# A change to a kernel

A Trainium2 kernel in Tile for eight cores. Each change is traced through the code before it is run; then its result is given, and at the end why.

## The inputs

From the reference program:

~~~python
D_MODEL = 1024
BATCH = 1
SEQ = 256
DEPTH = 1
CHUNK = 64
Q_BLOCK = 128
HG_HEADS = 8
HG_DK = 128
HG_DV = D_MODEL // HG_HEADS
HG_KW = HG_HEADS * HG_DK
HG_VW = HG_HEADS * HG_DV
FOX_HEADS = 8
FOX_DH = 128
FOX_W = FOX_HEADS * FOX_DH
MEM_LEN = 256
MEM_HEADS = 4
MEM_DH = D_MODEL // MEM_HEADS
D_FF = 2816
N_BRANCH = 2
EPS = 1e-6
IN_SPLITS = [HG_KW, HG_KW, HG_VW, HG_VW, FOX_W, FOX_W, FOX_W, FOX_HEADS, N_BRANCH * D_MODEL]
IN_COLS = sum(IN_SPLITS)
IN_OFFSETS = list(np.cumsum(IN_SPLITS)[:-1])
kernel_name = "hgrn2_fox_macaron_sandwich_hybrid"
_drawn_inputs = setup_float32
def setup_float32(seed: int = 0) -> dict:
    key = jax.random.key(0)
    ks = iter(jax.random.split(key, 40))
    f32 = jnp.float32
    def w(shape, fan_in):
        return jax.random.normal(next(ks), shape, f32) * (fan_in ** -0.5)
    def gain(shape):
        return 1.0 + 0.05 * jax.random.normal(next(ks), shape, f32)
    L, D = DEPTH, D_MODEL
    return {
        "x": jax.random.normal(next(ks), (BATCH, SEQ, D), f32),
        "mem": jax.random.normal(next(ks), (BATCH, MEM_LEN, D), f32),
        "ffn1_pre_g": gain((L, D)),
        "ffn1_w_in": w((L, D, 2 * D_FF), D),
        "ffn1_w_down": w((L, D_FF, D), D_FF),
        "ffn1_post_g": gain((L, D)),
        "mix_pre_g": gain((L, D)),
        "w_in": w((L, D, IN_COLS), D),
        "hg_lb_logits": 0.5 * jax.random.normal(next(ks), (L + 1, HG_HEADS, HG_DK), f32),
        "hg_norm_g": gain((L, HG_VW)),
        "fox_f_bias": 1.0 + 0.5 * jax.random.normal(next(ks), (L, FOX_HEADS), f32),
        "w_branch_a": w((L, HG_VW, D), HG_VW),
        "w_branch_b": w((L, FOX_W, D), FOX_W),
        "b_gate": 0.02 * jax.random.normal(next(ks), (L, N_BRANCH * D), f32),
        "w_out": w((L, D, D), D),
        "mix_post_g": gain((L, D)),
        "mem_pre_g": gain((L, D)),
        "mem_kv_g": gain((L, D)),
        "w_mq": w((L, D, D), D),
        "w_mkv": w((L, D, 2 * D), D),
        "w_mo": w((L, D, D), D),
        "mem_post_g": gain((L, D)),
        "ffn2_pre_g": gain((L, D)),
        "ffn2_w_in": w((L, D, 2 * D_FF), D),
        "ffn2_w_down": w((L, D_FF, D), D_FF),
        "ffn2_post_g": gain((L, D)),
    }
def setup_float32(seed=0):
    import zlib
    import numpy as np
    out = dict(_drawn_inputs(seed))
    spreads = {}
    factors = {'b_gate': 8.0, 'ffn2_pre_g': 2.951, 'ffn2_post_g': 4.199}
    for name, (base, spread) in spreads.items():
        noise = np.random.default_rng([zlib.crc32(name.encode()), seed]).standard_normal(out[name].shape)
        drawn = base * np.exp(spread * noise) if base else spread * noise
        out[name] = __import__('jax').numpy.asarray(drawn.astype(out[name].dtype))
    for name, factor in factors.items():
        out[name] = (out[name] * factor).astype(out[name].dtype)
    return out
def setup_inputs():
    return {k: jnp.asarray(v).astype(jnp.bfloat16) for k, v in setup_float32(0).items()}
~~~

## The kernel

This version passes the check below. Parts that the changes do not touch are left out, as marked.

~~~python
from concourse import mybir, bass
AF = mybir.ActivationFunctionType
ALU = mybir.AluOpType
AX = mybir.AxisListType
ET = mybir.EngineType
F32 = mybir.dt.float32
BF = mybir.dt.bfloat16
I8 = mybir.dt.int8
G8 = [list(range(8))]
CORES = ("core_a", "core_b", "hbm")
EPS = 1e-6
NEG = -1.0e30
# ... lines 13 to 21 left out
def kernel(tc, ins, outs):
# ... lines 23 to 25 left out
    mm = nc.tensor.matmul
    act = nc.scalar.activation
    tt = nc.vector.tensor_tensor
    ts = nc.vector.tensor_scalar
    stt = nc.vector.scalar_tensor_tensor
    def own(n):
        return bass.ds(pid * n, n)
    with (
        tc.sbuf_pool(name="const", bufs=1) as cp,
        tc.sbuf_pool(name="wts", bufs=1) as wp,
        tc.sbuf_pool(name="work", bufs=1) as sp,
        tc.sbuf_pool(name="tmp", bufs=2) as tp,
        tc.psum_pool(name="pw", bufs=1) as pwp,
        tc.psum_pool(name="ps", bufs=7) as pp,
        tc.manual_schedule(engines={ET.PE, ET.Activation, ET.DVE, ET.Pool, ET.SP}),
    ):
        zer = cp.tile([128, 256], BF, name="zer")
        nc.vector.memset(zer[:], 0.0)
        warm_ps = pwp.tile([128, 512], F32, name="warm_ps")
        def warm(n):
            for _ in range(n):
                mm(warm_ps[:, 0:256], zer[:, 0:128], zer[:], start=True, stop=True)
        def psum(name):
            return pp.tile([128, 512], F32, name=name, tag="bank")
        def psum_b(name):
            return pp.tile([128, 1024], BF, name=name, tag="bank")
        def wt(name, shape, dt=F32, tag=None):
            return sp.tile(shape, dt, name=name, tag=tag or "t_" + name)
# ... lines 54 to 59 left out
        for kb in range(8):
            nc.sync.dma_start(out=w1[:, kb], in_=w1_src[kb, :, :, own(352)])
        m_in = [wt(f"m_in{t}", [128, 1024], BF) for t in range(2)]
        for t in range(2):
            nc.sync.dma_start(out=m_in[t][:], in_=ins["mem"][0, t * 128:(t + 1) * 128, :])
# ... lines 65 to 70 left out
        ident = cp.tile([128, 128], BF, name="ident")
        nc.vector.memset(ident[:], 1.0)
        nc.gpsimd.affine_select(out=ident[:], in_=ident[:], compare_op=ALU.is_equal, fill=0.0, base=0,
                                pattern=[[-1, 128]], channel_multiplier=1)
        g_pre = cp.tile([8, 128], BF, name="g_pre")
        nc.gpsimd.dma_start(out=g_pre[:], in_=ins["ffn1_pre_g"][0, :].rearrange("(b c) -> b c", c=128))
        gr = cp.tile([80, 128], BF, name="gr")
# ... lines 78 to 80 left out
        epst = cp.tile([128, 1], F32, name="epst")
        nc.vector.memset(epst[:], EPS)
        ones = cp.tile([128, 128], BF, name="ones")
        nc.vector.memset(ones[:], 1.0)
        ones_f = cp.tile([128, 256], F32, name="ones_f")
        nc.vector.memset(ones_f[:], 1.0)
        keep = [cp.tile([128, 256], I8, name=f"keep{i}") for i in range(2)]
        causal = cp.tile([128, 128], BF, name="causal")
        identf = cp.tile([128, 128], F32, name="identf")
        for i in range(2):
            nc.vector.memset(keep[i][:], 1.0)
        nc.vector.memset(causal[:], 0.0)
        for i in range(2):
            nc.gpsimd.affine_select(out=keep[i][:], in_=keep[i][:], compare_op=ALU.is_ge, fill=0.0, base=-128 * i,
                                    pattern=[[1, 256]], channel_multiplier=-1)
        nc.gpsimd.affine_select(out=causal[:], in_=causal[:], compare_op=ALU.is_ge, fill=NEG, base=0,
                                pattern=[[-1, 128]], channel_multiplier=1)
        nc.gpsimd.tensor_copy(identf[:], ident[:])
        pick = cp.tile([128, 32], F32, name="pick")
        nc.gpsimd.tensor_copy(pick[:], ident[:, 0:32])
        for q in range(1, 4):
            nc.gpsimd.tensor_tensor(pick[:], pick[:], ident[:, 32 * q:32 * q + 32], ALU.add)
        side = cp.tile([128, 8], F32, name="side")
# ... lines 104 to 111 left out
        fb_row = cp.tile([128, 1], BF, name="fb_row")
        nc.vector.memset(fb_row[:], 0.0)
        nc.sync.dma_start(out=fb_row[0:1, :], in_=ins["fox_f_bias"][0:1, bass.ds(pid, 1)])
        w_in = ins["w_in"][0]
        wx_t = wp.tile([128, 8, 8, 128], BF, name="wx", tag="w16")
        wx = wx_t[:, 0:7]
        def load_x(*gs):
            for g in gs:
                nc.sync.dma_start(out=wx[:, g], in_=w_in[:, 1024 * g:1024 * g + 1024].rearrange("(kb p) c -> p kb c", p=128)[:, :, own(128)])
        load_x(1, 0)
        wf = cp.tile([128, 8, 1], BF, name="wf")
        wg = wp.tile([128, 8, 256], BF, name="wg")
        wkv = wp.tile([128, 8, 256], BF, name="wkv")
        nc.sync.dma_start(out=wkv[:], in_=ins["w_mkv"][0].rearrange("(kb p) c -> p kb c", p=128)[:, :, own(256)])
        is_v = cp.tile([128, 1], F32, name="is_v")
        nc.sync.dma_start(out=is_v[:], in_=side[:, bass.ds(pid, 1)])
        wba = wp.tile([128, 1024], BF, name="wba")
        wbb = wp.tile([128, 1024], BF, name="wbb")
        def gate(ap):
            nc.gpsimd.memset(ap, 0.0)
# ... lines 132 to 138 stand in the diff
            gate(w[0:1, ks[0], 0:1])
            src = ins[name][0].rearrange("(kb p) d -> p kb d", p=128)
            for i in ks:
# ... lines 142 to 149 stand in the diff
            return load_sq("w_out", "wo", None, range(0, 6))
        def loads_3():
            wmq = load_sq("w_mq", "wmq")
            wmo = load_sq("w_mo", "w16")
            w2 = wp.tile([128, 8, 2, 352], BF, name="w2", tag="w_ffn")
# ... lines 155 to 158 left out
        def xbuf(name, f, tag=None):
            return (wt("s_" + name, [128, 8, f], BF, tag=tag), wt("r_" + name, [128, 8, f], BF))
# ... lines 161 to 164 left out
        a2a_g = xbuf("g", 64)
# ... lines 166 to 174 left out
        recvs = [p[1] for p in a2a_f1 + a2a_b + [a2a_a, a2a_g]] + h1_r + h2_r + [kv_r, o_rt]
        with tc.collective(replica_groups=G8, shared_outs=[r[:] for r in recvs], sems=len(recvs) + 5) as cc:
# ... lines 177 to 181 left out
            def send_each(pair):
                src, dst = pair
                sem = cc.sems[next(sem_i)]
                inc = cc.remote_dma_broadcast_einops(dst[:], src[:], remote_sem=sem, rearrange="R P S F -> S P R F")
                return lambda: cc.wait_inc(sem, inc, acquire=[dst[:]])
            def rstd_of(ss, name, n):
                l = tp.tile([128, n], F32, name=name + "_l", tag=f"l{n}")
                r = tp.tile([128, n], F32, name=name + "_r", tag=f"r{n}", bufs=4)
# ... lines 190 to 201 stand in the diff
                pss = [psum_b("tr") for _ in range(4)]
                for t in range(2):
                    if t == 1:
                        mid()
                    for b in range(8):
                        j = b % 2
                        nc.tensor.transpose(pss[b // 2][:, j * 256 + t * 128:j * 256 + t * 128 + 128],
                                            xn[t][:, b * 128:(b + 1) * 128], ident[:])
                end()
                for b2 in range(4):
                    ps = pss[b2]
                    if b2 % 2 == 0:
                        tt(hT[:, 2 * b2:2 * b2 + 2, :], ps[:, 0:512].rearrange("p (b r) -> p b r", b=2),
                           gain[:, 2 * b2:2 * b2 + 2].unsqueeze(2).to_broadcast([128, 2, 256]), ALU.mult)
                    else:
                        for j in range(2):
                            b = 2 * b2 + j
                            act(hT[:, b, :], ps[:, j * 256:(j + 1) * 256], AF.Copy, scale=gain[:, b:b + 1])
                return hT
            def gcol(i):
                return gt[:, 8 * i:8 * i + 8]
            def bc(g, n=8):
                return g.unsqueeze(2).to_broadcast([128, n, 32])
            def v3(ap, n=8):
                return ap.rearrange("p (b r) -> p b r", b=n)
            def rowbc(r, n=8):
                return r.unsqueeze(1).to_broadcast([128, n, 32])
            def hs(h):
                return slice(128 * h, 128 * h + 128)
            class Junction:
                def __init__(self, name, gp, gn, eng):
                    self.name, self.gp, self.gn = name, gp, gn
                    self.gpn = cp.tile([128, 8], F32, name=name + "_gpn")
                    eng.tensor_tensor(self.gpn[:], gp, gn, ALU.mult)
                    gp2 = cp.tile([128, 8], F32, name=name + "_gp2")
                    eng.tensor_tensor(gp2[:], gp, gp, ALU.mult)
                    self.G2 = wt(name + "_G2", [128, 8, 128], BF, tag="t_G2")
                    eng.tensor_copy(self.G2[:], gp2[:].unsqueeze(2).to_broadcast([128, 8, 128]))
                def prepare(self, x, sx, eng):
# ... lines 241 to 243 left out
                    eng.tensor_tensor(v3(self.xg[:]), v3(x[:]), bc(self.gp), ALU.mult)
                    eng.tensor_tensor(v3(self.xgn[:]), v3(x[:]), bc(self.gn), ALU.mult)
                def run(self, y, dst, send, fill):
# ... lines 247 to 251 left out
                    sy, ss = psum(n + "_sy"), psum(n + "_ss")
                    for h in range(2):
                        act(sq[:, hs(h)], y[h], AF.Square)
                        tt(p1[:, hs(h)], y[h], self.xg[:, hs(h)], ALU.mult)
                    for b in range(8):
                        mm(sy[:, 0:32], ones[:], sq[:, b * 32:(b + 1) * 32], start=b == 0, stop=b == 7)
                    for b in range(8):
                        mm(ss[:, 0:32], self.G2[:, b, :], sq[:, b * 32:(b + 1) * 32], start=b == 0, stop=b == 7)
                    for b in range(8):
                        mm(ss[:, 32:64], ones[:], p1[:, b * 32:(b + 1) * 32], start=b == 0, stop=b == 7)
                    fill()
                    l = tp.tile([128, 32], F32, name=n + "_l", tag="j_l")
                    sv = tp.tile([128, 32], F32, name=n + "_sv", tag="j_sv")
                    r1 = tp.tile([128, 32], F32, name=n + "_r1", tag="j_r1")
                    v = tp.tile([128, 32], F32, name=n + "_v", tag="j_v")
                    u = tp.tile([128, 32], F32, name=n + "_u", tag="j_u")
                    act(l[:], sy[:, 0:32], AF.Ln, bias=epst[:], scale=1.0 / 1024)
                    act(sv[:], l[:], AF.Exp, scale=0.5)
                    ts(v[:], sy[:, 0:32], 1.0 / 1024, EPS, ALU.mult, ALU.add)
                    tt(v3(gyn[:, hs(0)], 4), v3(y[0], 4), bc(self.gpn[:, 0:4], 4), ALU.mult)
                    tt(v[:], v[:], self.sx[:], ALU.mult)
                    tt(v3(gyn[:, hs(1)], 4), v3(y[1], 4), bc(self.gpn[:, 4:8], 4), ALU.mult)
                    tt(v[:], v[:], ss[:, 0:32], ALU.add)
                    tt(u[:], ss[:, 32:64], sv[:], ALU.mult)
                    stt(u[:], u[:], 2.0, v[:], ALU.mult, ALU.add)
                    l2_ = tp.tile([128, 32], F32, name=n + "_l2", tag="j_l2")
                    r2 = tp.tile([128, 32], F32, name=n + "_r2", tag="j_r2")
                    act(l2_[:], u[:], AF.Ln, scale=1.0 / 1024)
                    act(r2[:], l2_[:], AF.Exp, scale=-0.5)
                    act(r1[:], l[:], AF.Exp, scale=-0.5)
                    m1 = wt("j_m1", [128, 128])
                    nc.gpsimd.tensor_tensor(v3(m1[:], 4), v3(self.xgn[:, hs(1)], 4), rowbc(sv[:], 4), ALU.mult)
                    nc.gpsimd.tensor_tensor(m1[:], m1[:], gyn[:, hs(1)], ALU.add)
                    tt(v3(self.xgn[:, hs(0)], 4), v3(self.xgn[:, hs(0)], 4), rowbc(sv[:], 4), ALU.mult)
                    tt(gyn[:, hs(0)], gyn[:, hs(0)], self.xgn[:, hs(0)], ALU.add)
                    tt(v3(dst[:, hs(0)], 4), v3(gyn[:, hs(0)], 4), rowbc(r2[:], 4), ALU.mult)
                    ret = [send(0)] if send else None
                    tt(v3(dst[:, hs(1)], 4), v3(m1[:], 4), rowbc(r2[:], 4), ALU.mult)
                    if send:
                        ret.append(send(1))
                    for h in range(2):
                        tt(v3(gy[:, hs(h)], 4), v3(y[h], 4), bc(self.gp[:, 4 * h:4 * h + 4], 4), ALU.mult)
                    def residual():
                        xn = tp.tile([128, 256], F32, name=n + "_x", tag="xres")
                        sx2 = wt(n + "_sx", [128, 32])
                        nc.gpsimd.tensor_tensor(v3(gy[:]), v3(gy[:]), rowbc(r1[:]), ALU.mult)
                        nc.gpsimd.tensor_tensor(xn[:], self.x[:], gy[:], ALU.add)
# ... lines 299 to 302 left out
            def ffn_up(rhs, w, name, waits):
                nj = [128, 128, 96]
                gu = [psum(f"{name}_gu{j}") for j in range(3)]
# ... lines 306 to 308 left out
                for i, ks in enumerate(halves):
                    if waits:
                        waits[i]()
                    for j in range(3):
                        for kb in ks:
                            for g in range(2):
                                mm(gu[j][0:nj[j], g * 256:(g + 1) * 256], w[:, kb, g, j * 128:j * 128 + nj[j]], rhs(kb),
                                   start=kb == 0 and g == 0, stop=kb == 7, skip_group_check=True)
                for j in range(3):
                    n = nj[j]
                    sl = tp.tile([128, 256], F32, name="sl", tag="sl")
                    act(sl[0:n], gu[j][0:n, 0:256], AF.Silu)
                    tt(ac[0:n, j, :], sl[0:n], gu[j][0:n, 256:512], ALU.mult)
                nc.scalar.preload_act_table_set(TAB_LN)
                return ac
            def ffn_down(ac, wd, pairs, name, mid=None):
                nj = [128, 128, 96]
                waits = []
                for h in range(2):
                    s, _ = pairs[h]
                    pss = [psum(f"{name}_d") for _ in range(2)]
                    for js in ((0, 1), (2,)) if h == 0 else ((0, 1, 2),):
                        for q in range(2):
                            for i in range(2):
                                b = 4 * h + 2 * q + i
                                for j in js:
                                    mm(pss[q][:, i * 256:(i + 1) * 256], wd[0:nj[j], j, b * 128:(b + 1) * 128],
                                       ac[0:nj[j], j, :], start=i == 0 and j == 0, stop=j == 2, skip_group_check=True)
                    for q in range(2):
# ... lines 338 to 341 left out
                        else:
                            nc.scalar.copy(o, i_)
                    waits.append(send_each(pairs[h]))
# ... lines 345 to 347 left out
            def ffn_reduce(waits, pairs, name, fill=lambda h: None):
                ys = []
                for h in range(2):
                    fill(h)
                    y = psum(f"{name}_y{h}")
                    waits[h]()
                    for src in range(8):
                        mm(y[:, 0:128], ident[:], pairs[h][1][:, src, :], start=src == 0, stop=src == 7)
                    ys.append(y[:, 0:128])
                return ys
            warm(12)
            gpre = cp.tile([128, 8], F32, name="gpre")
            gp_ps = psum_b("g_ps")
            def gains_pre():
                nc.tensor.transpose(gp_ps[:, 0:8], g_pre[:], ident[0:8, 0:8])
                nc.vector.tensor_copy(gpre[:], gp_ps[:, 0:8])
            hT = transp(x_in, gpre[:], "hT", gains_pre)
            scr = wt("x_scr", [128, 4, 1024], BF, tag="t_d_all")
# ... lines 366 to 372 stand in the diff
            gu = [psum(f"f1_gu{j}") for j in range(3)]
            ac = wt("f1_act", [128, 3, 256], BF, tag="act")
            rb_ps = psum("rb_ps")
            rb = wt("rb", [128, 256], tag="t_j_xgn")
            def up_mm(kb, j):
                for g in range(2):
                    mm(gu[j][0:nj[j], g * 256:(g + 1) * 256], w1[:, kb, g, j * 128:j * 128 + nj[j]], hT[:, kb, :],
                       start=kb == 0 and g == 0, stop=kb == 7, skip_group_check=True)
# ... lines 381 to 383 left out
            for j in range(3):
                for kb in range(4, 8):
                    up_mm(kb, j)
                if j == 0:
                    for t in range(2):
                        mm(rb_ps[:, 128 * t:128 * t + 128], ones_f[:, 0:128], dgx[:, t, :], start=True, stop=True)
                    nc.scalar.copy(rb[:], rb_ps[:, 0:256])
            for j in range(3):
                n = nj[j]
                sl = tp.tile([128, 256], F32, name="sl", tag="sl")
                ul = tp.tile([128, 256], F32, name="ul", tag="ul")
                tt(sl[0:n], gu[j][0:n, 0:256], rb[0:n], ALU.mult)
                act(sl[0:n], sl[0:n], AF.Silu)
                tt(ul[0:n], gu[j][0:n, 256:512], rb[0:n], ALU.mult)
                (nc.gpsimd if j < 1 else nc.vector).tensor_tensor(ac[0:n, j, :], sl[0:n], ul[0:n], ALU.mult)
            gt = cp.tile([128, 80], F32, name="gt")
            x0 = tp.tile([128, 256], F32, name="x0", tag="xres")
            def gains():
                ps_gt = psum_b("gt_ps")
                nc.tensor.transpose(ps_gt[:, 0:80], gr[:], ident[0:80, 0:80])
                ps_xo = psum_b("xo_ps")
                for b in range(8):
                    nc.tensor.transpose(ps_xo[:, b * 32:(b + 1) * 32], x_own[:, b * 128:(b + 1) * 128], ident[0:32, 0:32])
                nc.vector.tensor_copy(gt[:], ps_gt[:, 0:80])
                nc.vector.tensor_copy(x0[:], ps_xo[:, 0:256])
            memT = transp(m_in, gcol(4), "memT", lambda: None, gains)
            sq0 = wt("sq0", [128, 256], BF, tag="t_j_sq")
            act(sq0[:], x0[:], AF.Square)
            (g_f1post, g_mixpre, g_mixpost, g_mempre, g_memkv, g_mempost, g_f2pre, g_f2post) = [gcol(i) for i in range(8)]
            g_hg = gt[:, 64:65]
            nc.gpsimd.tensor_scalar(g_f1post, g_f1post, 0.5, None, ALU.mult)
# ... lines 415 to 428 stand in the diff
            ps = psum("sx0")
            for b in range(8):
# ... lines 431 to 446 stand in the diff
                    mm(k_ps[:, 256 * j:256 * j + 256], wkv[:, kb, 128 * j:128 * j + 128], memT[:, kb, :], start=kb == 0, stop=kb == 7)
            y = ffn_reduce(w_f1, a2a_f1, "f1", lambda h: mem_k(0, range(4 * h, 4 * h + 4)))
            rbm_ps = psum("rbm_ps")
            def mem_kv():
                for t in range(2):
                    mm(rbm_ps[:, 128 * t:128 * t + 128], ones_f[:, 0:128], dgm[:, t, :], start=True, stop=True)
                mem_k(1)
                for t in range(2):
                    for kb in range(8):
                        mm(v_ps[:, 256 * t:256 * t + 256], memT[:, kb, t * 128:(t + 1) * 128], wkv[:, kb, :],
# ... lines 457 to 464 stand in the diff
            kh = wt("kh", [128, 512], BF, tag="t_qk")
            tt(kh[:].rearrange("p (j m) -> p j m", j=2), k_ps[:].rearrange("p (j m) -> p j m", j=2),
# ... lines 467 to 485 stand in the diff
                for kb in ks:
                    mm(ps, w(kb), h1v[kb // 4][:, kb % 4], start=kb == 0, stop=kb == 7, skip_group_check=True)
            def sig_lanes(x, e, sg):
                act(e, x, AF.Exp, scale=-1.0)
                act(sg, e, AF.Ln, bias=1.0)
                act(sg, sg, AF.Exp, scale=-1.0)
            ps_f, ps_q, ps_c = psum("ps_f"), psum("ps_q"), psum("ps_c")
            for h in range(2):
                w_h1[h]()
                ks = range(4 * h, 4 * h + 4)
                proj(ps_f[:, 0:256], lambda kb: wx[:, 1, kb, :], ks)
# ... lines 497 to 509 stand in the diff
                for kb in range(8):
                    mm(ps_v[:, t * 256:t * 256 + 256], h1c[:, kb, 128 * t:128 * t + 128], wx[:, 2:7:4, kb, :],
                       start=kb == 0, stop=kb == 7)
            xf = wt("xf", [128, 256], tag="rows1")
            ts(xf[:], ps_f[:, 0:256], -43.0, None, ALU.max)
            e_f, l1, l2 = wt("e_f", [128, 256]), wt("l1", [128, 256]), wt("l2", [128, 256])
            act(e_f[:], xf[:], AF.Exp, scale=-1.0)
            act(l1[:], e_f[:], AF.Ln, bias=1.0)
            act(l2[:], e_f[:], AF.Ln, bias=1.0, scale=lbc)
            xq, s_q = wt("xq", [128, 256]), wt("s_q", [128, 256])
            ts(xq[:], ps_q[:, 0:256], -43.0, None, ALU.max)
            w_kv = send_all(kv_r, kv_s[:])
            b, bk = wt("b", [128, 256]), wt("bk", [128, 256])
            stt(bk[:], xf[:], nlo, l1[:], ALU.add, ALU.add)
# ... lines 524 to 533 stand in the diff
            b_mr = b_m.rearrange("p (c r) o -> p c r o", c=8)
            bk_c = bk[:].rearrange("p (c s) -> p c s", c=8)
            def kb_half(t, h):
                return t[:, 512 * h:512 * h + 512].rearrange("p (c r s) -> p c r s", c=4, r=4)
            lv = [(1280, 32), (1536, 64), (1792, 128)]
            def level(off, w, eng):
                n = 128 // w
                bv = b[:].rearrange("p (n h i) -> p n h i", n=n, h=2)
                bkv = bk[:].rearrange("p (n h i) -> p n h i", n=n, h=2)
                ref = bv[:, :, 0, w - 1:w].to_broadcast([128, n, w])
                eng.tensor_tensor(d_all[:, off + 128:off + 256].rearrange("p (n i) -> p n i", n=n), bv[:, :, 1, :], ref, ALU.subtract)
# ... lines 545 to 550 stand in the diff
               b[:].rearrange("p (n i) -> p n i", i=8), b_m.to_broadcast([128, 32, 8]), ALU.subtract)
            for h in range(2):
                tt(kb_half(d_all, h), b_mr[:, 4 * h:4 * h + 4].to_broadcast([128, 4, 4, 32]),
                   bk_c[:, 4 * h:4 * h + 4, :].unsqueeze(2).to_broadcast([128, 4, 4, 32]), ALU.subtract)
            level(*lv[2], nc.vector)
            act(e_all[:, 1024:1280], d_all[:, 1024:1280], AF.Exp)
            for h in range(2):
                act(e_all[:, 512 * h:512 * h + 512], d_all[:, 512 * h:512 * h + 512], AF.Exp)
# ... lines 559 to 575 stand in the diff
            vv = wt("vv", [128, 2, 2, 128], BF)
            nc.scalar.copy(vv[:].rearrange("p t c v -> p (t c v)"), ps_v[:])
            act(sg[:], sg[:], AF.Ln, bias=1.0)
            act(sg[:], sg[:], AF.Exp, scale=-1.0)
            ps_s = psum("ps_s")
            for i in (1, 0):
# ... lines 582 to 588 stand in the diff
            for c in range(8):
                i, p0 = c // 4, 32 * (c % 4)
                for r in range(4):
                    t0 = 32 * c + 8 * r
                    mm(ps_a[p0:p0 + 32, i * 256 + t0:i * 256 + t0 + 8],
                       e_all[:, (4 * c + r) * 32:(4 * c + r) * 32 + 32], e_all[:, 1024 + t0:1024 + t0 + 8],
                       start=True, stop=True, skip_group_check=True, tile_position=(0, p0))
            off = lv[0][0]
            for n in range(4):
                i, p0 = n // 2, 64 * (n % 2)
                t0 = 64 * n + 32
                mm(ps_a[p0:p0 + 32, i * 256 + t0:i * 256 + t0 + 32],
                   e_all[:, off + 32 * n:off + 32 * n + 32], e_all[:, off + 128 + 32 * n:off + 160 + 32 * n],
                   start=True, stop=True, skip_group_check=True, tile_position=(0, p0))
            off = lv[1][0]
            for n in range(2):
                mm(ps_a[0:64, 64:128] if n == 0 else ps_a[0:64, 256 + 192:512],
                   e_all[:, off + 64 * n:off + 64 * n + 64], e_all[:, off + 128 + 64 * n:off + 192 + 64 * n],
# ... lines 607 to 635 stand in the diff
            ps_t = psum("pt_ps")
            mm(ps_t[:, 128:256], pes[1][:, 0:128], ident[:], start=True, stop=True)
            mm(ps_t[:, 256:384], pes[1][:, 128:256], ident[:], start=True, stop=True)
            mm(ps_t[:, 0:128], pes[0][:, 0:128], ident[:], start=True, stop=True)
            pt = wt("pt", [128, 384], BF)
            nc.scalar.copy(pt[:], ps_t[:, 0:384])
# ... lines 642 to 654 stand in the diff
                    ps = psum(name)
                    for i in range(2):
                        bl = 2 * q + i
                        mm(ps[:, i * 256:(i + 1) * 256], w[:, bl * 128:(bl + 1) * 128], o[:], start=True, stop=True)
                    o_ = s[q // 2][:, :, (q % 2) * 64:(q % 2) * 64 + 64].rearrange("p s (b r) -> p b s r", b=2)
                    i_ = ps[:].rearrange("p (b s r) -> p b s r", b=2, s=8)
                    if q % 2 == 0:
                        nc.vector.tensor_copy(o_, i_)
                    else:
# ... lines 664 to 697 stand in the diff
                w_b[h]()
                for src in range(8):
                    mm(ps_yb[h][:, 0:128], ident[:], a2a_b[h][1][:, src, :], start=src == 0, stop=src == 7)
            w_g()
            gr_ = a2a_g[1][:].rearrange("p (g q) (j r) -> p g (q j) r", g=2, j=2)
            nc.gpsimd.tensor_tensor(v3(ya[:, hs(1)], 4), v3(ya[:, hs(1)], 4), gr_[:, 0, 4:8], ALU.mult)
            tt(v3(ya[:, hs(0)], 4), v3(ya[:, hs(0)], 4), gr_[:, 0, 0:4], ALU.mult)
            for h in range(2):
                tt(v3(yb[:, hs(h)], 4), v3(ps_yb[h][:, 0:128], 4), gr_[:, 1, 4 * h:4 * h + 4], ALU.mult)
                tt(ym[:, hs(h)], ya[:, hs(h)], yb[:, hs(h)], ALU.add)
            def square_mm(w, r, name):
                pss = [psum(name + str(h)) for h in range(2)]
                for ks, bs in ((range(4), range(8)), (range(4, 8), range(4)), (range(4, 8), range(4, 8))):
                    for kb in ks:
                        for b_ in bs:
                            mm(pss[b_ // 4][:, (b_ % 4) * 32:(b_ % 4) * 32 + 32], w[:, kb, b_ * 128:(b_ + 1) * 128],
                               r[:, kb * 32:(kb + 1) * 32], start=kb == 0 and b_ % 4 == 0, stop=kb == 7, skip_group_check=True)
# ... lines 715 to 717 left out
            x2, _ = j2.run(z, hm, None, lambda: warm(10))
# ... lines 719 to 724 left out
            ts(qm[:, 128:256], z[1], 1.0 / 16, None, ALU.mult)
            w_kv()
            ps_m = psum("ps_m")
            for h in range(4):
                for k in range(2):
                    bl = 2 * h + k
                    mm(ps_m[32 * h:32 * h + 32, 0:256], qm[:, bl * 32:(bl + 1) * 32], kv_r[:, h, 256 * k:256 * k + 256],
                       start=k == 0, stop=k == 1, skip_group_check=True, tile_position=(0, 32 * h))
            st = wt("stm", [128, 3])
            nc.vector.tensor_reduce(st[:, 0:1], ps_m[:, 0:256], axis=AX.X, op=ALU.max, negate=True)
            pm = wt("pm", [128, 256], BF)
            act(pm[:], ps_m[:, 0:256], AF.Exp, bias=st[:, 0:1])
            ps = psum("pm_ps")
            for t in range(2):
                mm(ps[:, t * 128:(t + 1) * 128], pm[:, t * 128:(t + 1) * 128], ident[:], start=True, stop=True)
            pmt = wt("pmt", [128, 256], BF)
            nc.vector.tensor_copy(pmt[:], ps[:, 0:256])
            ps_ms = psum("ps_ms")
            for t in range(2):
                mm(ps_ms[:, 0:128], ones[:], pmt[:, t * 128:(t + 1) * 128], start=t == 0, stop=t == 1)
            rs = wt("rs", [128, 128])
            act(rs[:], ps_ms[:, 0:128], AF.Ln)
            act(rs[:], rs[:], AF.Exp, scale=-1.0)
            om = wt("om", [128, 256], BF)
            for hh in range(2):
                ps_mo = psum("ps_mo")
# ... lines 751 to 755 left out
                tt(om[:, hs(hh)].rearrange("p (h k r) -> p h k r", h=2, k=2),
                   ps_mo[:, 0:128].rearrange("p (h k r) -> p h k r", h=2, k=2),
                   rs[:, 64 * hh:64 * hh + 64].rearrange("p (h r) -> p h r", h=2).unsqueeze(2).to_broadcast([128, 2, 2, 32]), ALU.mult)
            z = square_mm(wmo, om, "mo")
            wd2 = wp.tile([128, 3, 1024], BF, name="wd2", tag="w_down")
            x3, w_h2 = j3.run(z, h2_s, lambda h: send_all(h2_r[h], h2_s[:, hs(h)]), lambda: warm(14))
            gate(wd2[0:1, 0, 0:1])
# ... lines 763 to 766 left out
            ps_xr = psum("xr_ps")
            def xr_mm(bs):
                for b_ in bs:
                    q = b_ // 2
                    nc.tensor.transpose(ps_xr[32 * q:32 * q + 32, (b_ % 2) * 128:(b_ % 2) * 128 + 128],
                                        x3[:, b_ * 32:(b_ + 1) * 32], identf[:], tile_position=(0, 32 * q))
# ... lines 773 to 780 left out
            act(sq[:, hs(0)], y[0], AF.Square)
            tt(v3(gy[:, hs(0)], 4), v3(y[0], 4), bc(g_f2post[:, 0:4], 4), ALU.mult)
            act(sq[:, hs(1)], y[1], AF.Square)
            tt(v3(gy[:, hs(1)], 4), v3(y[1], 4), bc(g_f2post[:, 4:8], 4), ALU.mult)
            ps_ss = psum("f_ss")
            for b_ in range(8):
                mm(ps_ss[:, 0:32], ones[:], sq[:, b_ * 32:(b_ + 1) * 32], start=b_ == 0, stop=b_ == 7)
            r1 = rstd_of(ps_ss[:, 0:32], "f_r", 32)
            ps = psum_b("o_ps")
            for b_ in range(8):
                q = b_ // 2
                nc.tensor.transpose(ps[32 * q:32 * q + 32, (b_ % 2) * 128:(b_ % 2) * 128 + 128],
                                    gy[:, b_ * 32:(b_ + 1) * 32], ident[:], tile_position=(0, 32 * q))
            rc = wt("rc", [128, 33])
            stt(rc[:, 1:33], r1[:], 1.0, pick[:], ALU.mult, ALU.mult, accum_out=rc[:, 0:1])
            stt(o_s[:], ps[:, 0:256], rc[:, 0:1], xr[:], ALU.mult, ALU.add)
            w_o = [send_all(o_r[q], o_s[32 * q:32 * q + 32]) for q in range(4)]
            for q in range(4):
                w_o[q]()
                eng = nc.sync if q % 2 == 0 else nc.scalar
                eng.dma_start(out=out[0][:, q * 256:(q + 1) * 256].rearrange("(r p) c -> p r c", p=32), in_=o_r[q][:])
~~~

## The check

Each version is built for the chip and then run in the instruction-level simulator with its race detector on. The run must end, and the outputs must be finite and agree with the reference within bounds. A version can fail by a data race, a semaphore race, a deadlock, NaN or inf, wrong values, a read of memory that it has not written, or a refusal by the build. The simulator fills memory that was never written with NaN and refuses most reads of bytes that still belong to an earlier tile. Tile gives a tile its slot at its first write; tiles of one tag take their slots in the order in which the code first writes them, while other ready work may be reordered; a deadlock over slots is found when the kernel is built.

## Change 1, to the kernel above

~~~diff
--- before.py
+++ after.py
@@ -132,7 +132,7 @@
         def loads_1():
             gate(wf[0:1, 0, 0:1])
             nc.sync.dma_start(out=wf[:], in_=w_in[:, 7168:7176].rearrange("(kb p) c -> p kb c", p=128)[:, :, bass.ds(pid, 1)])
-            load_x(4, 5)
+            load_x(4, 5, 3)
         def load_sq(name, tag, w=None, ks=range(8)):
             if w is None:
                 w = wp.tile([128, 8, 1024], BF, name=name + "_sb", tag=tag)
@@ -142,8 +142,8 @@
                 nc.sync.dma_start(out=w[:, i], in_=src[:, i, :])
             return w
         def loads_2():
-            gate(wx[0:1, 3, 0, 0:1])
-            load_x(3, 2, 6)
+            gate(wx[0:1, 2, 0, 0:1])
+            load_x(2, 6)
             nc.sync.dma_start(out=wg[:], in_=w_in[:, 7176:9224].rearrange("(kb p) c -> p kb c", p=128)[:, :, own(256)])
             nc.sync.dma_start(out=wba[:], in_=ins["w_branch_a"][0])
             nc.sync.dma_start(out=wbb[:], in_=ins["w_branch_b"][0])
@@ -190,12 +190,13 @@
                 act(l[:], ss, AF.Ln, bias=epst[:], scale=1.0 / 1024)
                 act(r[:], l[:], AF.Exp, scale=-0.5)
                 return r
-            def row_ss(x_, junk, eng):
-                ss = tp.tile([128, 1], F32, name="ss", tag="ss", bufs=4)
+            def row_ss(x_, junk, eng, ss=None):
+                if ss is None:
+                    ss = tp.tile([128, 1], F32, name="ss", tag="ss", bufs=4)[:]
                 if eng is nc.scalar:
-                    act(junk, x_, AF.Square, accum_out=ss[:])
+                    act(junk, x_, AF.Square, accum_out=ss)
                 else:
-                    eng.scalar_tensor_tensor(junk, x_, 1.0, x_, ALU.mult, ALU.mult, accum_out=ss[:])
+                    eng.scalar_tensor_tensor(junk, x_, 1.0, x_, ALU.mult, ALU.mult, accum_out=ss)
                 return ss
             def transp(xn, gain, name, mid=lambda: None, end=lambda: None):
                 hT = wt(name, [128, 8, 256], BF)
@@ -366,7 +367,7 @@
             xss = [row_ss(x_in[0][:], scr[:, 0, :], nc.vector), row_ss(x_in[1][:], scr[:, 1, :], nc.scalar)]
             dgx = wt("dgx", [128, 2, 128], F32, tag="t_j_xg")
             for t in range(2):
-                rx = rstd_of(xss[t][:], f"rx{t}", 1)
+                rx = rstd_of(xss[t], f"rx{t}", 1)
                 ts(dgx[:, t, :], identf[:], rx[:], None, ALU.mult)
             nc.scalar.preload_act_table_set(TAB_SILU)
             nj = [128, 128, 96]
@@ -415,14 +416,12 @@
             nc.gpsimd.tensor_scalar(g_f2post, g_f2post, 0.5, None, ALU.mult)
             A = wt("A", [128, 2, 256], BF)
             nc.gpsimd.memset(A[:], 0.0)
-            fbx = cp.tile([128, 256], BF, name="fbx")
-            nc.gpsimd.tensor_copy(fbx[:], fb_row[:].to_broadcast([128, 256]))
             j1 = Junction("j1", g_f1post, g_mixpre, nc.gpsimd)
             j1.prepare(x0, None, nc.gpsimd)
             mscr = wt("m_scr", [128, 2, 1024], BF, tag="t_d_all")
-            mss = [None] * 2
+            mss = cp.tile([128, 2], F32, name="mss")
             def mem_ss():
-                mss[1] = row_ss(m_in[1][:], mscr[:, 1, :], nc.scalar)
+                row_ss(m_in[1][:], mscr[:, 1, :], nc.scalar, mss[:, 1:2])
             w_f1 = ffn_down(ac, wd1, a2a_f1, "f1", mem_ss)
             nc.scalar.preload_act_table_set(TAB_LN)
             loads_1()
@@ -431,16 +430,29 @@
                 mm(ps[:, 0:32], ones[:], sq0[:, b * 32:(b + 1) * 32], start=b == 0, stop=b == 7)
             j1.sx = wt("sx0", [128, 32])
             ts(j1.sx[:], ps[:, 0:32], 1024 * EPS, None, ALU.add)
-            mss[0] = row_ss(m_in[0][:], mscr[:, 0, :], nc.vector)
-            rm = [rstd_of(mss[t][:], f"rm{t}", 1) for t in range(2)]
+            lbt = cp.tile([128, 5], F32, name="lbt")
+            pts = nc.gpsimd.tensor_scalar
+            nc.gpsimd.tensor_tensor(lbt[:, 0:1], gt[:, 68:69], gt[:, 67:68], ALU.subtract)
+            pts(lbt[:, 0:1], lbt[:, 0:1], 43.0, -43.0, ALU.min, ALU.max)
+            act(lbt[:, 1:2], lbt[:, 0:1], AF.Exp)
+            act(lbt[:, 2:3], lbt[:, 1:2], AF.Ln, bias=1.0)
+            act(lbt[:, 3:4], lbt[:, 2:3], AF.Exp, scale=-1.0)
+            nc.gpsimd.tensor_tensor(lbt[:, 4:5], lbt[:, 2:3], lbt[:, 0:1], ALU.subtract)
+            pts(lbt[:, 3:4], lbt[:, 3:4], 2.5e-8, None, ALU.max)
+            lbc, nlo = lbt[:, 3:4], lbt[:, 4:5]
+            nbg = cp.tile([128, 2], F32, name="nbg")
+            pts(nbg[:], gt[:, 65:67], -1.0, None, ALU.mult)
+            row_ss(m_in[0][:], mscr[:, 0, :], nc.vector, mss[:, 0:1])
+            rm2 = rstd_of(mss[:], "rm", 2)
+            rm = [rm2[:, t:t + 1] for t in range(2)]
             dgm = wt("dgm", [128, 2, 128], F32, tag="t_b")
             for t in range(2):
-                nc.gpsimd.tensor_scalar(dgm[:, t, :], identf[:], rm[t][:], None, ALU.mult)
+                nc.gpsimd.tensor_scalar(dgm[:, t, :], identf[:], rm[t], None, ALU.mult)
             is_k = cp.tile([128, 1], F32, name="is_k")
             nc.gpsimd.tensor_scalar(is_k[:], is_v[:], -1.0, 1.0, ALU.mult, ALU.add)
             rmv = [tp.tile([128, 1], F32, name=f"rmv{t}", tag="rmv") for t in range(2)]
             for t in range(2):
-                nc.gpsimd.tensor_tensor(rmv[t][:], rm[t][:], is_v[:], ALU.mult)
+                nc.gpsimd.tensor_tensor(rmv[t][:], rm[t], is_v[:], ALU.mult)
             k_ps, v_ps = psum("k_ps"), psum("v_ps")
             def mem_k(j, kbs=range(8)):
                 for kb in kbs:
@@ -457,8 +469,9 @@
                            start=kb == 0, stop=kb == 7)
             x1, w_h1 = j1.run(y, h1_s, lambda h: send_all(h1_r[h], h1_s[:, hs(h)]), mem_kv)
             wo = loads_2()
-            wf_b = cp.tile([128, 8, 128], BF, name="wf_b")
-            nc.gpsimd.tensor_copy(wf_b[:], wf[:].to_broadcast([128, 8, 128]))
+            tri = cp.tile([128, 2, 256], BF, name="tri")
+            for i in range(2):
+                nc.gpsimd.tensor_copy(tri[:, i, :], keep[i][:])
             x1, sx1 = x1()
             rbm = wt("rbm", [128, 256], tag="t_bk")
             act(rbm[:], rbm_ps[:, 0:256], AF.Copy, scale=is_k[:])
@@ -467,19 +480,6 @@
                rbm[:].unsqueeze(1).to_broadcast([128, 2, 256]), ALU.mult)
             for t in range(2):
                 stt(kv_s[:, 256 * t:256 * t + 256], v_ps[:, 256 * t:256 * t + 256], rmv[t][:], kh[:, 256 * t:256 * t + 256], ALU.mult, ALU.add)
-            lbt = cp.tile([128, 6], F32, name="lbt")
-            tt(lbt[:, 0:1], gt[:, 68:69], gt[:, 67:68], ALU.subtract)
-            ts(lbt[:, 0:1], lbt[:, 0:1], 43.0, -43.0, ALU.min, ALU.max)
-            act(lbt[:, 0:1], lbt[:, 0:1], AF.Exp)
-            ts(lbt[:, 1:2], lbt[:, 0:1], 1.0, None, ALU.add)
-            nc.vector.reciprocal(lbt[:, 1:2], lbt[:, 1:2])
-            tt(lbt[:, 2:3], lbt[:, 0:1], lbt[:, 1:2], ALU.mult)
-            ts(lbt[:, 3:4], lbt[:, 1:2], 2.5e-8, None, ALU.max)
-            act(lbt[:, 4:5], lbt[:, 2:3], AF.Ln)
-            ts(lbt[:, 5:6], lbt[:, 4:5], -1.0, None, ALU.mult)
-            lbc, nlo = lbt[:, 3:4], lbt[:, 5:6]
-            nbg = cp.tile([128, 2], F32, name="nbg")
-            ts(nbg[:], gt[:, 65:67], -1.0, None, ALU.mult)
             h1v = [h1_r[h][:].rearrange("p s (b r) -> p b s r", b=4) for h in range(2)]
             h1c = wt("h1c", [128, 8, 256], BF, tag="t_hT")
             def proj(ps, w, ks=range(8), stop=True):
@@ -497,13 +497,14 @@
                 proj(ps_q[:, 0:256], lambda kb: wx[:, 0, kb, :], ks)
                 nc.gpsimd.tensor_copy(h1c[:, 4 * h:4 * h + 4].rearrange("p b (s r) -> p s b r", r=32),
                                       h1_r[h][:].rearrange("p s (b r) -> p s b r", b=4))
-            mm(ps_c[:, 0:256], ones[:], fbx[:], start=True, stop=False, skip_group_check=True)
-            for kb in range(8):
-                mm(ps_c[:, 0:256], wf_b[:, kb, :], h1v[kb // 4][:, kb % 4], start=False, stop=kb == 7, skip_group_check=True)
             ps_g = psum("ps_g")
             proj(ps_g[:, 0:256], lambda kb: wx[:, 3, kb, :])
             ps_k = psum("ps_k")
             proj(ps_k[:, 0:256], lambda kb: wx[:, 4, kb, :])
+            for t in range(2):
+                mm(ps_c[:, t:t + 1], ones[:], fb_row[:], start=True, stop=False, skip_group_check=True)
+                for kb in range(8):
+                    mm(ps_c[:, t:t + 1], h1c[:, kb, 128 * t:128 * t + 128], wf[:, kb, :], start=False, stop=kb == 7, skip_group_check=True)
             proj(ps_k[:, 256:512], lambda kb: wx[:, 5, kb, :])
             ps_v = psum("ps_v")
             for t in range(2):
@@ -524,10 +525,12 @@
             nc.vector.tensor_tensor_scan(b[:], l2[:], l1[:], 0.0, ALU.add, ALU.subtract)
             tt(bk[:], bk[:], b[:], ALU.add)
             sig_lanes(xq[:], s_q[:], s_q[:])
-            za = wt("za", [128, 256])
-            zf = wt("zf", [128, 256])
-            act(za[:], ps_c[:, 0:256], AF.Abs)
+            za = cp.tile([128, 2], F32, name="za")
+            zf = cp.tile([128, 2], F32, name="zf")
+            act(za[:], ps_c[:, 0:2], AF.Abs)
             act(za[:], za[:], AF.Exp, scale=-1.0)
+            act(za[:], za[:], AF.Ln, bias=1.0)
+            nc.vector.tensor_copy(zf[:], ps_c[:, 0:2])
             d_all = wt("d_all", [128, 2048])
             e_all = wt("e_all", [128, 2048], BF)
             b_m = b[:].rearrange("p (n i) -> p n i", i=8)[:, :, 3:4]
@@ -545,6 +548,15 @@
                 eng.tensor_tensor(d_all[:, off:off + 128].rearrange("p (n i) -> p n i", n=n), ref, bkv[:, :, 0, :], ALU.subtract)
             level(*lv[0], nc.gpsimd)
             level(*lv[1], nc.gpsimd)
+            nz = cp.tile([128, 2], F32, name="nz")
+            pts(nz[:], zf[:], 0.0, None, ALU.min)
+            nc.gpsimd.tensor_tensor(nz[:], za[:], nz[:], ALU.subtract)
+            z_hl = wt("z_hl", [128, 2, 2, 128], BF, tag="t_h1_s")
+            for p in range(2):
+                for t in range(2):
+                    pts(z_hl[:, t, p, :], ones[:], nz[:, t:t + 1], None, ALU.mult)
+                if p == 0:
+                    nc.gpsimd.tensor_tensor(nz[:], nz[:], z_hl[:, :, 0, 0], ALU.subtract)
             j2 = Junction("j2", g_mixpost, g_mempre, nc.gpsimd)
             j2.prepare(x1, sx1, nc.gpsimd)
             tt(d_all[:, 1024:1280].rearrange("p (n i) -> p n i", i=8),
@@ -559,17 +571,14 @@
             qq = wt("qq", [128, 256], BF)
             tt(qq[:], s_q[:], xq[:], ALU.mult)
             tt(e_all[:, 1024:1280], e_all[:, 1024:1280], qq[:], ALU.mult)
-            act(za[:], za[:], AF.Ln, bias=1.0)
-            stt(zf[:], ps_c[:, 0:256], 0.0, za[:], ALU.min, ALU.subtract)
             qk = wt("qk", [128, 512], BF)
-            nc.scalar.copy(qk[:], ps_k[:])
+            act(qk[:, 0:256], ps_k[:, 0:256], AF.Copy, scale=1.0 / 128.0 ** 0.5)
+            nc.scalar.copy(qk[:, 256:512], ps_k[:, 256:512])
             act(e_all[:, 1280:2048], d_all[:, 1280:2048], AF.Exp)
             for off, w in lv:
                 n = 128 // w
                 ev = e_all[:, off + 128:off + 256].rearrange("p (n i) -> p n i", n=n)
                 tt(ev, ev, qq[:].rearrange("p (n h i) -> p n h i", n=n, h=2)[:, :, 1, :], ALU.mult)
-            cn = wt("cn", [128, 256])
-            nc.vector.tensor_tensor_scan(cn[:], ones_f[:], zf[:], 0.0, ALU.mult, ALU.subtract)
             sg = wt("sg", [128, 256])
             act(sg[:], ps_g[:, 0:256], AF.Exp, scale=-1.0)
             ts(sg[:], sg[:], 1.0e18, None, ALU.min)
@@ -582,7 +591,10 @@
                 n = 128 + 128 * i
                 s_ = ps_s[:, 256 * i:256 * i + n]
                 mm(s_, qk[:, i * 128:(i + 1) * 128], qk[:, 256:256 + n], start=True, stop=False, skip_group_check=True)
-                mm(s_[:, n - 128:n], ident[:], causal[:], start=False, stop=True, skip_group_check=True)
+                mm(s_[:, n - 128:n], ident[:], causal[:], start=False, stop=False, skip_group_check=True)
+                for u in range(i + 1):
+                    for p in range(2):
+                        mm(s_[:, 128 * u:n], z_hl[:, u, p, :], tri[:, u, 128 * u:n], start=False, stop=(u, p) == (i, 1), skip_group_check=True)
             ps_a = psum("ps_a")
             for i in range(2):
                 mm(ps_a[:, 256 * i:256 * i + 256], zer[:, 0:128], zer[:], start=True, stop=True, skip_group_check=True)
@@ -607,29 +619,21 @@
                    start=True, stop=True, skip_group_check=True)
             off = lv[2][0]
             mm(ps_a[:, 128:256], e_all[:, off:off + 128], e_all[:, off + 128:off + 256], start=True, stop=True, skip_group_check=True)
-            sbs, sts, pes = [None] * 2, [None] * 2, [None] * 2
-            def fox_max(i):
+            sts, pes = [None] * 2, [None] * 2
+            for i in (1, 0):
                 n = 128 + 128 * i
-                sbs[i] = sb = wt(f"sb{i}", [128, 256], tag=f"t_m_in{i}")
-                stt(sb[:, 0:n], ps_s[:, 256 * i:256 * i + n], 1.0 / 128.0 ** 0.5, cn[:, 0:n], ALU.mult, ALU.add)
-                sts[i] = st = wt(f"st{i}", [128, 3])
-                nc.vector.tensor_reduce(st[:, 0:1], sb[:, 0:n], axis=AX.X, op=ALU.max, negate=True)
-            def fox_exp(i):
+                sts[i] = st = wt(f"st{i}", [128, 1])
+                nc.vector.tensor_reduce(st[:], ps_s[:, 256 * i:256 * i + n], axis=AX.X, op=ALU.max, negate=True)
+            for i in (1, 0):
                 n = 128 + 128 * i
                 pes[i] = pe = wt(f"pe{i}", [128, 256], BF)
-                act(pe[:, 0:n], sbs[i][:, 0:n], AF.Exp, bias=sts[i][:, 0:1])
-            fox_max(1)
-            fox_max(0)
-            fox_exp(1)
-            fox_exp(0)
+                act(pe[:, 0:n], ps_s[:, 256 * i:256 * i + n], AF.Exp, bias=sts[i][:])
             nc.vector.copy_predicated(A[:, 0, :], keep[0][:], ps_a[:, 0:256])
             nc.vector.copy_predicated(A[:, 1, 128:256], keep[1][:, 128:256], ps_a[:, 384:512])
             gl = sg
             stt(gl[:], ps_g[:, 0:256], g_hg, sg[:], ALU.mult, ALU.mult)
-            ps_w = psum("ps_w")
-            for j in range(2):
-                proj(ps_w[:, 256 * j:256 * j + 256], lambda kb: wg[:, kb, 128 * j:128 * j + 128])
-            warm(2)
+            ps_w = [psum(f"ps_w{j}") for j in range(2)]
+            proj(ps_w[0][:, 0:256], lambda kb: wg[:, kb, 0:128])
             ps_oa = psum("ps_oa")
             mm(ps_oa[:, 0:256], vv[:, 0, 0, :], A[:, 0, :], start=True, stop=False, skip_group_check=True)
             mm(ps_oa[:, 128:256], vv[:, 1, 0, :], A[:, 1, 128:256], start=False, stop=True, skip_group_check=True)
@@ -642,13 +646,14 @@
             oa = wt("oa", [128, 256], BF)
             tt(oa[:], ps_oa[:, 0:256], gl[:], ALU.mult)
             act(a2a_a[0][:, :, 256:288], ps_oa[:, 0:256].rearrange("p (s r) -> p s r", s=8), AF.Square)
+            proj(ps_w[1][:, 0:256], lambda kb: wg[:, kb, 128:256])
+            gx = wt("gx", [128, 512], tag="rows0")
+            for j in range(2):
+                act(gx[:, 256 * j:256 * j + 256], ps_w[j][:, 0:256], AF.Exp, bias=nbg[:, j:j + 1], scale=-1.0)
             ps_ob, ps_os = psum("ps_ob"), psum("ps_os")
             for ps, l0, l1_ in ((ps_ob, vv[:, 0, 1, :], vv[:, 1, 1, :]), (ps_os, ones[:], ones[:])):
                 mm(ps[:, 0:256], l0, pt[:, 0:256], start=True, stop=False, skip_group_check=True)
                 mm(ps[:, 128:256], l1_, pt[:, 256:384], start=False, stop=True, skip_group_check=True)
-            gx = wt("gx", [128, 512], tag="rows0")
-            for j in range(2):
-                act(gx[:, 256 * j:256 * j + 256], ps_w[:, 256 * j:256 * j + 256], AF.Exp, bias=nbg[:, j:j + 1], scale=-1.0)
             def branch(w, o, s, name, sent=lambda h: None):
                 ret = []
                 for q in range(4):
@@ -664,34 +669,33 @@
                         nc.scalar.copy(o_, i_)
                         ret.append(sent(q // 2))
                 return ret
+            ro = wt("ro", [128, 256])
+            act(ro[:], ps_os[:, 0:256], AF.Ln)
+            act(ro[:], ro[:], AF.Exp, scale=-1.0)
+            ob = wt("ob", [128, 256], BF)
+            ts(gx[:], gx[:], 1.0e18, None, ALU.min)
+            tt(ob[:], ps_ob[:, 0:256], ro[:], ALU.mult)
             branch(wba, oa, [a2a_a[0][:, :, 128 * h:128 * h + 128] for h in range(2)], "br_a")
             w_a = send_each(a2a_a)
-            ro = wt("ro", [128, 256], tag="t_cn")
-            act(ro[:], ps_os[:, 0:256], AF.Ln)
-            act(ro[:], ro[:], AF.Exp, scale=-1.0)
-            ts(gx[:], gx[:], 1.0e18, None, ALU.min)
-            ob = wt("ob", [128, 256], BF)
-            tt(ob[:], ps_ob[:, 0:256], ro[:], ALU.mult)
             w_b = branch(wbb, ob, [p[0] for p in a2a_b], "br_b", lambda h: send_each(a2a_b[h]))
+            act(gx[:], gx[:], AF.Ln, bias=1.0)
+            act(a2a_g[0][:].rearrange("p s (j r) -> p j s r", j=2),
+                gx[:].rearrange("p (j s r) -> p j s r", j=2, s=8), AF.Exp, scale=-1.0)
+            w_g = send_each(a2a_g)
             load_sq("w_out", "wo", wo, range(6, 8))
+            warm(16)
             w_a()
             ps_ss = psum("ps_ss")
             for src in range(8):
                 mm(ps_ss[:, 0:32], ones[:], a2a_a[1][:, src, 256:288], start=src == 0, stop=src == 7)
             ra = rstd_of(ps_ss[:, 0:32], "ra", 32)
-            act(gx[:], gx[:], AF.Ln, bias=1.0)
-            act(a2a_g[0][:].rearrange("p s (j r) -> p j s r", j=2),
-                gx[:].rearrange("p (j s r) -> p j s r", j=2, s=8), AF.Exp, scale=-1.0)
-            w_g = send_each(a2a_g)
             wmq, wmo, w2 = loads_3()
-            warm(6)
             ps_ya = psum("ps_ya")
             for src in range(8):
                 mm(ps_ya[:, 0:256], ident[:], a2a_a[1][:, src, 0:256], start=src == 0, stop=src == 7)
-            ya = wt("ya", [128, 256], tag="t_za")
+            ya = wt("ya", [128, 256], tag="t_ya")
             tt(v3(ya[:]), v3(ps_ya[:, 0:256]), rowbc(ra[:]), ALU.mult)
-            warm(6)
-            yb = wt("yb", [128, 256], tag="t_zf")
+            yb = wt("yb", [128, 256], tag="t_yb")
             ym = wt("ym", [128, 256], BF)
             ps_yb = [psum(f"ps_yb{h}") for h in range(2)]
             for h in range(2):
~~~

### Trace

1. Hunks in order.
- `loads_1`/`loads_2`: group 3 of `wx` is loaded earlier, and the gate moves to group 2.
- `row_ss` takes an optional `ss` and returns an AP; `rstd_of(xss[t], ...)` follows.
- `fbx` goes; `mss` becomes one [128,2] tile.
- `lbt` and `nbg` move earlier onto Pool and ACT; `rm` becomes columns of `rm2`.
- `wf_b` gives way to `tri`.
- `ps_c` shrinks to two columns and is written after `ps_k`'s first half.
- `za`, `zf`, `nz`, `z_hl` (tag `t_h1_s`) replace the scan `cn`.
- q is scaled at evacuation; `ps_s` gains the causal and decay matmuls; `sbs` goes.
- `ps_w` takes two banks; `gx`, `ro`, `ob` and the `a2a_g` send move; warm counts and the tags of `ya`, `yb`, `ro` change.

2. Weights. Is group 3 of `wx` complete before its reader? `load_x(4, 5, 3)` writes all of `wx[:, 3]` and `proj(ps_g...)` reads it as a tile dependency. Groups 1, 0, 4, 5, 3, 2, 6 make all seven. The gate `wx[0:1, 2, 0, 0:1]` is a Pool memset that the DMA of group 2 then overwrites, so nothing of it survives.

3. `mss`. Who writes both columns? `mem_ss` writes `mss[:, 1:2]` on ACT through `ffn_down`'s `mid`, and the DVE `row_ss(m_in[0][:], ..., mss[:, 0:1])` writes the other. Only then comes `rstd_of(mss[:], "rm", 2)`, with tile tags `l2` and `r2`; the Junction tiles are tagged `j_l2` and `j_r2`, so they do not clash. `rm[t]` is a [128,1] AP, legal as scalar for `dgm` and as input for `rmv`.

4. `lbt`. Is the algebra the same? Let g be the clipped difference. Old: column 3 = max(1/(1+e^g), 2.5e-8), and nlo = -ln(e^g/(1+e^g)). New: column 2 = ln(1+e^g), column 3 = e^(-col2) = 1/(1+e^g), column 4 = col2 - g, which is -ln sigmoid(g). With g = 0, both give 0.5 and 0.693; at g = -43 the new column 4 is 43, and at g = 43 it is near 0. `gt` is filled in `gains()` before. The Pool–ACT hops run forward only: lbt0, act 1, 2, 3, Pool 4, Pool 3. No instruction waits for a later one.

5. Forget logits. Old `ps_c` held the logit along the free axis. New: `mm(ps_c[:, t:t + 1], h1c[:, kb, 128 * t:128 * t + 128], wf[:, kb, :], ...)` has K=128 channels, M=128 positions, N=1, so partition p of column t is position 128t+p. The bias is `ones` against `fb_row`, which is zero but for row 0: exactly the bias on every partition. `h1c` columns are (s r), the same position order as `h1v` in the old matmul. Both Pool copies of `h1c` precede in code and are tile dependencies.

6. Does `start=True` for t=1 harm column 0? The Trainium skill's PSUM page says the flag clears written bits over the whole bank and leaves data. Column 0 has finished all nine matmuls, so its data stays. Nine matmuls for column 1 follow, with eight accumulating onto set bits.

7. Softplus. `za` = ln(1+e^-|x|), `zf` = x, `nz` = za - min(x,0) = -logsigmoid(x). At x=1: 0.313 - 0 = 0.313, correct; at x=-1: 0.313+1 = 1.313, correct. ACT reads `ps_c` and DVE copies it; those two readers share a bank, and Tile serializes pairs of engines in one bank within a tensor.

8. `z_hl`. p=0: t=0 and t=1 get bf16(nz) across 128 columns, then `nz - z_hl[:, :, 0, 0]`, a [128,2] view, leaves the residue; p=1 writes it. All four blocks are written before any matmul. About 16 bits of each term survive, enough beside bf16 q and k.

9. Prefix sum. `keep[u][k,j]` is 1 where j - 128u - k >= 0, and `tri` is its bf16 cast. i=0: n=128, u=0 over columns 0:128 sums nz[k] for k<=j. i=1: u=0 over 0:256 adds block 0, and u=1 over 128:256 adds k with 128+k <= j. Column 200 thus gets positions 0..200, which is the old `cn[200]`. `keep` was only a mask before and now its value counts: `memset(keep[i][:], 1.0)` stores one and the select fills 0.0, so the products are 1 or 0. Row broadcast is right, since every column of the stationary block is equal.

10. Score scale. Old: (qk + causal)/sqrt(128) + cn. New: q scaled, then causal unscaled, then cn. NEG of -1e30 masks either way, and the first column of each row is unmasked, so the maximum is finite and `Exp` yields no NaN. Stops: i=1 ends at (1,1), i=0 at (0,1). The order (1, 0) means i=0's start clears bits after i=1 is complete.

11. Readers of `ps_s`. DVE reduces both halves and ACT reads both. Could reduce(0) and exp(1) collide on the bank? They lie in one tile, which the same bank serialization covers. Each `pe` bias has been written by its `sts[i]` reduction.

12. Tag `t_h1_s`. Could `z_hl`, 1024 bytes, overwrite `h1_s` while it is being sent? The tile of that name is declared in left-out lines. The printed reads of `h1_s` are the two `send_all` calls in `j1.run`, long before; slot release depends on all accessors, so the first `z_hl` write waits for them. That wait depends on nothing Pool does later. If the tag is otherwise unused it is simply a new slot. `z_hl` is last read by the score matmuls.

13. PSUM slots, seven under `bank`. First writes: f, q, g, k, c, v, s, then a, w0, oa, t, w1, ob, os, br. Taken strictly in turn: a needs f (read by `xf`), w0 needs q, oa needs g (last read by `gl`, which precedes on DVE and needs no oa), t needs k, w1 needs c, ob needs v, os needs s (freed by the `pe` exps), br needs a and then w0, the latter freed by the `gx` activations ahead of the branches. No release lies behind its waiter.

14. Reordered tail. ACT: square, `gx` exp, `ro`, branch copies, `gx` Ln, `a2a_g` write. DVE: `gx` min, `ob`, then copies. `gx` is clipped before Ln. Sends keep the order a, b0, b1, g, so `next(sem_i)` hands out the same indices; g is sent before `w_a()`, and its data does not depend on the a receive. Extra warm matmuls write only `warm_ps`, which none reads.

15. Space. `fbx` (512) and `wf_b` (2048) leave; `tri` (1024), 512 more for `z_hl` and several small tiles come. `ro`, `ya`, `yb` replace `cn`, `za`, `zf` at 1024 bytes each. The sum shrinks.

16. Weighing. No fault is found in the printed lines. The riskiest new access is Pool's first write of `z_hl` into the slot tagged `t_h1_s`, closed by the release waiting on the `send_all` reads; next is `tri` taking `keep` as numbers, closed by the memset to 1.0. The forecast is that the version builds and agrees with the reference.

Verdict before the run: it passes the check (chance of passing: 84 in 100).

### Result

The version passed the check.

## Why change 1 passed

A near version read memory that it had not written, or went out of bounds:

~~~text
concourse.bass_interp.WorkerFailure: Worker process crashed during simulation: 1 (exit code 1), 2 (exit code 1), 3 (exit code 1), 4 (exit code 1), 5 (exit code 1), 6 (exit code 1), 7 (exit code 1), 8 (exit code 1)
Worker 1 raised RuntimeError: Attempt to read data for psum tensor ps_w1_875 (id: 38) accessed memory that's potentially conflicting with
- ps_v_717 (line 49, id: 34)
(The other workers' errors are in this exception's `raised`, and on stderr.)
~~~

From that version to this one:

~~~diff
--- before.py
+++ after.py
@@ -646,9 +646,9 @@
             oa = wt("oa", [128, 256], BF)
             tt(oa[:], ps_oa[:, 0:256], gl[:], ALU.mult)
+            act(a2a_a[0][:, :, 256:288], ps_oa[:, 0:256].rearrange("p (s r) -> p s r", s=8), AF.Square)
+            proj(ps_w[1][:, 0:256], lambda kb: wg[:, kb, 128:256])
             gx = wt("gx", [128, 512], tag="rows0")
             for j in range(2):
                 act(gx[:, 256 * j:256 * j + 256], ps_w[j][:, 0:256], AF.Exp, bias=nbg[:, j:j + 1], scale=-1.0)
-            act(a2a_a[0][:, :, 256:288], ps_oa[:, 0:256].rearrange("p (s r) -> p s r", s=8), AF.Square)
-            proj(ps_w[1][:, 0:256], lambda kb: wg[:, kb, 128:256])
             ps_ob, ps_os = psum("ps_ob"), psum("ps_os")
             for ps, l0, l1_ in ((ps_ob, vv[:, 0, 1, :], vv[:, 1, 1, :]), (ps_os, ones[:], ones[:])):
@@ -684,4 +684,5 @@
             w_g = send_each(a2a_g)
             load_sq("w_out", "wo", wo, range(6, 8))
+            warm(16)
             w_a()
             ps_ss = psum("ps_ss")
@@ -690,5 +691,4 @@
             ra = rstd_of(ps_ss[:, 0:32], "ra", 32)
             wmq, wmo, w2 = loads_3()
-            warm(6)
             ps_ya = psum("ps_ya")
             for src in range(8):
@@ -696,5 +696,4 @@
             ya = wt("ya", [128, 256], tag="t_ya")
             tt(v3(ya[:]), v3(ps_ya[:, 0:256]), rowbc(ra[:]), ALU.mult)
-            warm(6)
             yb = wt("yb", [128, 256], tag="t_yb")
             ym = wt("ym", [128, 256], BF)
~~~

The riskiest place is the split of the branch-gate projection into two banks, `ps_w = [psum(f"ps_w{j}") for j in range(2)]`, because the second bank is filled late. In this version `proj(ps_w[1][:, 0:256], ...)` stands before the loop `act(gx[:, 256 * j:256 * j + 256], ps_w[j][:, 0:256], AF.Exp, ...)`, so each `Exp` reads a bank that its own matmuls have written.

The near version had the same lines with the loop first and the projection after it. At j = 1 the activation read `ps_w1` before any write. A tile gets its slot at its first write, so that read had none of its own, and the simulator stopped on "psum tensor ps_w1_875", naming `ps_v_717` as the conflicting tile. The rule comes from the check's text and the message. The same edit also moved the `AF.Square` line and warm counts; neither touches `ps_w1`.

The other risks close in the code: `z_hl` is filled for both t and p before the score matmuls, `tri` copies 1.0 and 0.0 from `keep`, and `h1c` keeps the position order of the old `h1v`. That all this holds on a chip is not run.

The trace in hindsight. The forecast was right, but the deciding order, `proj(ps_w[1]...)` before the `gx` loop, is never stated as a check; step 13 only lists "t, w1, ob" as first writes and step 14 "square, `gx` exp".
Step 1 is false in "`ps_s` gains the causal and decay matmuls": the causal matmul stood there before, and only its `stop` flag changes.
Step 13's order of first writes, "f, q, g, k, c, v, s", agrees with the code. Its pairings rest on "Taken strictly in turn", which is an assumption, and the near version's message does not bear out "w1 needs c": it names `ps_v_717` for `ps_w1_875`.
Step 15 need not count `sb0` and `sb1`, which shared the slots `t_m_in0` and `t_m_in1` with the larger `m_in` tiles that stay. Its "512 more for `z_hl`" is a figure resting on the left-out shape of `h1_s`; the bytes of `z_hl`, 1024, are right. Step 12 rests on that unseen declaration too. The pass shows that the tiles fit and that no such overwrite was found; it does not confirm the figure.

To carry over. When one PSUM tile is split into per-half tiles whose matmuls are moved apart, check for each half that its matmuls stand in the code before the loop that reads all halves.
